# A change to a kernel

A Trainium2 kernel in raw Bass. Each change is traced through the code before it is run; then its result is given, and at the end why.

## The inputs

From the reference program:

~~~python
D_MODEL = 2048
BATCH = 1
SEQ = 512
DEPTH = 1
CHUNK = 64
HEAD_DIM = 128
SWA_Q_HEADS = 8
SWA_KV_HEADS = 2
SWA_GROUP = SWA_Q_HEADS // SWA_KV_HEADS
WINDOW = 128
WINDOW_CHUNKS = WINDOW // CHUNK
FOX_HEADS = 8
Q_BLOCK = 128
ROPE_THETA = 10000.0
D_FF = ((8 * D_MODEL // 3 + 255) // 256) * 256
EPS = 1e-6
NEG_INF = -1e30
SWA_Q_W = SWA_Q_HEADS * HEAD_DIM
SWA_KV_W = SWA_KV_HEADS * HEAD_DIM
FOX_W = FOX_HEADS * HEAD_DIM
IN_WIDTHS = (SWA_Q_W, SWA_KV_W, SWA_KV_W, FOX_W, FOX_W, FOX_W, FOX_HEADS, D_MODEL, D_MODEL)
IN_TOTAL = sum(IN_WIDTHS)
kernel_name = 'hybrid_swa_sink_fox_swiglu_adaln_block'
_drawn_inputs = setup_inputs
def setup_inputs(seed: int = 0) -> dict:
    key = jax.random.key(seed)
    ks = jax.random.split(key, 20)
    L, D = DEPTH, D_MODEL
    def nrm(k, shape, scale):
        return jax.random.normal(k, shape, jnp.float32) * scale
    return {
        'x': nrm(ks[0], (BATCH, SEQ, D), 1.0),
        'c': nrm(ks[1], (BATCH, D), 1.0),
        'w_ada': nrm(ks[2], (L, D, 6 * D), 0.5 * D ** -0.5),
        'b_ada': nrm(ks[3], (L, 6 * D), 0.01),
        'norm1_w': 1.0 + nrm(ks[4], (L, D), 0.02),
        'w_in': nrm(ks[5], (L, D, IN_TOTAL), D ** -0.5),
        'b_forget': 1.0 + nrm(ks[6], (L, FOX_HEADS), 0.5),
        'swa_q_norm_w': 1.0 + nrm(ks[7], (L, HEAD_DIM), 0.02),
        'swa_k_norm_w': 1.0 + nrm(ks[8], (L, HEAD_DIM), 0.02),
        'swa_sinks': nrm(ks[9], (L, SWA_Q_HEADS), 0.5),
        'fox_q_norm_w': 1.0 + nrm(ks[10], (L, HEAD_DIM), 0.02),
        'fox_k_norm_w': 1.0 + nrm(ks[11], (L, HEAD_DIM), 0.02),
        'w_o_swa': nrm(ks[12], (L, SWA_Q_W, D), SWA_Q_W ** -0.5),
        'w_o_fox': nrm(ks[13], (L, FOX_W, D), FOX_W ** -0.5),
        'w_out': nrm(ks[14], (L, D, D), D ** -0.5),
        'norm2_w': 1.0 + nrm(ks[15], (L, D), 0.02),
        'w_ffn_in': nrm(ks[16], (L, D, 2 * D_FF), D ** -0.5),
        'w_ffn_out': nrm(ks[17], (L, D_FF, D), D_FF ** -0.5),
    }
def setup_inputs(seed=0):
    import zlib
    import numpy as np
    out = dict(_drawn_inputs(seed))
    spreads = {}
    factors = {'b_ada': 5.848,
     'norm1_w': 8.0,
     'swa_q_norm_w': 8.0,
     'swa_k_norm_w': 8.0,
     'swa_sinks': 8.0,
     'fox_q_norm_w': 8.0,
     'fox_k_norm_w': 8.0,
     'norm2_w': 8.0}
    for name, (base, spread) in spreads.items():
        noise = np.random.default_rng([zlib.crc32(name.encode()), seed]).standard_normal(out[name].shape)
        drawn = base * np.exp(spread * noise) if base else spread * noise
        out[name] = __import__('jax').numpy.asarray(drawn.astype(out[name].dtype))
    for name, factor in factors.items():
        out[name] = (out[name] * factor).astype(out[name].dtype)
    return out
~~~

## The kernel

This version passes the check below. Parts that the changes do not touch are left out, as marked.

~~~python
from contextlib import ExitStack
import numpy as np
import concourse.bass as bass
from concourse import mybir
P = 128
ALU = mybir.AluOpType
ACT = mybir.ActivationFunctionType
F32 = mybir.dt.float32
F32R = mybir.dt.float32r
D = 2048
S = 512
TB = S // P
KD = D // P
DH = 128
# ... lines 15 to 31 left out
UK = 4
UN = 2 * P
RING = 4
LEAD = 3
GK = 2
G_N = KD // GK
RG = (4, 4, 4, 2, 2)
RG0 = (0, 4, 8, 12, 14)
R_SLOTS = 3
# ... lines 41 to 45 left out
C_R, C_N, C_I = B_R + B_N * (B_I - 1) + B_LAST, 4, D // UN
D_R, D_N, D_I = C_R + C_N * C_I, 8, D // UN // 2
E_R = D_R + D_N * D_I
STEP = KD // UK
# ... lines 50 to 54 left out
C_U = B_U + B_N * (B_I - 1) + B_LAST
D_U = C_U + 2 * C_N * C_I
HB = 2 * P
BLOCKS = 7
# ... lines 59 to 65 stand in the diff
    table = []
    for s in range(PAIRS):
        for g in range(PG):
            table.append((0, g, s, PAIRS))
    for g in range(PG, FG):
        for s in range(PAIRS):
            table.append((1, g, s, PAIRS))
# ... lines 73 to 80 stand in the diff
LAST_C = len(CHUNKS) - 1
Q_BASE = [sum(7 * g[3] for g in GROUPS[:i]) for i in range(NG)]
S_BASE = [sum(g[3] for g in GROUPS[:i]) for i in range(NG)]
STEPS = [(i, idx, d) for i in range(NG) for idx in range(7) for d in range(GROUPS[i][3])]
RING2 = 3
def step_no(i, idx, d):
    return Q_BASE[i] + idx * GROUPS[i][3] + d
def done_no(i, idx):
    return step_no(i, idx, GROUPS[i][3] - 1) + 1
ROWS0 = P + 3 * S + 2 * P
CONST_W = ROWS0 + 2 * S + HQ
def shape_constants():
    half = DH // 2
# ... lines 94 to 108 left out
def build_block(nc, x, c, w_ada, b_ada, norm1_w, w_in, b_forget, swa_q_norm_w, swa_k_norm_w,
                swa_sinks, fox_q_norm_w, fox_k_norm_w, w_o_swa, w_o_fox, w_out, norm2_w,
                w_ffn_in, w_ffn_out, consts, out):
    with ExitStack() as ctx:
        def sem(name):
            return ctx.enter_context(nc.semaphore(name))
        T = 4 * S
        arena_base = (nc.sbuf_base + 31) // 32 * 32
        arena_bytes = nc.sbuf_usable_end - arena_base
        def at(name, offset, cols, dt=F32):
            assert offset + 4 * cols <= arena_bytes, (name, offset, cols)
            return nc.alloc_sbuf_tensor_at(name, [P, cols], dt, offset=arena_base + offset)
        H = 0
        STORE = H + 2 * KD * T
        RAW = STORE + 36 * T
        WHI = RAW + RING * 4 * UK * UN
        WLO = WHI + RING * 4 * UK * UN
        SMALL = WLO + RING * 4 * UK * UN
        ONES = SMALL + 2400
        FORGET = ONES + 4 * P
# ... lines 129 to 157 left out
        mov = at("mov", H, PAIRS * 2 * CW, F32R)
        blocks_of = [at("blocks0", STORE + 24 * T, 8 * HB), at("blocks1", STORE + 28 * T, 8 * HB)]
        ht = at("ht", STORE + 32 * T, 2 * S)
        q12 = [at("q12_0", STORE + 34 * T, 2 * HB, F32R), at("q12_1", FORGET + 9 * T, 2 * HB, F32R)]
        u_stage = at("u_stage", STORE + 28 * T, 2 * CW, F32R)
        w_sum = [at("w_sum0", WHI + 14 * T, 4 * HB), at("w_sum1", FORGET + 7 * T, 4 * HB)]
# ... lines 164 to 179 stand in the diff
        small_all = at("small_all", SMALL, (ONES - SMALL) // 4)
        small, o = {}, 0
        for name, cols in (("ident", P), ("ones", P), ("mod", 6 * KD), ("bada", 6 * KD), ("vec", 52),
# ... lines 183 to 189 left out
        ident, ones, mod, bada, vec = (small[n] for n in ("ident", "ones", "mod", "bada", "vec"))
# ... lines 191 to 230 left out
        bank = [ctx.enter_context(nc.psum_tensor(f"bank{b}", [P, S], F32)) for b in range(8)]
        x_fm = nc.dram_tensor("x_fm", [KD, P, S], F32).ap()
        gate_fm = nc.dram_tensor("gate_fm", [2 * KD, P, S], F32).ap()
        y_fm = nc.dram_tensor("y_fm", [KD, P, S], F32).ap()
        u_fm = nc.dram_tensor("u_fm", [FG, BLOCKS, P, S], F32).ap()
        y_tm = nc.dram_tensor("y_tm", [TB, P, D], F32).ap()
        g2_row = nc.dram_tensor("g2_row", [1, D], F32).ap()
        raw_landed = [sem(f"raw_landed{s}") for s in range(RING)]
# ... lines 239 to 242 left out
        x_landed = [sem(f"x_landed{t}") for t in range(TB)]
        ones_set, vecs_turned, vecs_copied, cact_done = (
            sem("ones_set"), sem("vecs_turned"), sem("vecs_copied"), sem("cact_done"))
        chunk_landed = [sem(f"chunk_landed{j}") for j in range(R_SLOTS)]
        weights_ready = sem("weights_ready")
        g_landed = [sem("g_landed0"), sem("g_landed1")]
        x_squared, r_root, r_ready, diag_ready = (
            sem("x_squared"), sem("r_root"), sem("r_ready"), sem("diag_ready"))
        x_turned, xt_copied, xt_dve, x_spilled, xn_ready, xn_copied = (
            sem("x_turned"), sem("xt_copied"), sem("xt_dve"), sem("x_spilled"), sem("xn_ready"), sem("xn_copied"))
# ... lines 253 to 273 left out
        xr_landed = [sem("xr_landed0"), sem("xr_landed1")]
# ... lines 275 to 277 left out
        e_raw = [sem(f"e_raw{n}") for n in range(RING)]
        sums_done, hi_p, hi_s, lo_p, lo_s = sem("sums_done"), sem("hi_p"), sem("hi_s"), sem("lo_p"), sem("lo_s")
        e_unit, prod_done = sem("e_unit"), sem("prod_done")
        h2_blocks, h2_comb, h2_hi, q_ready = sem("h2_blocks"), sem("h2_comb"), sem("h2_hi"), sem("q_ready")
        ev_act, ev_dve = sem("ev_act"), sem("ev_dve")
        t_ready, h2_hi_t = sem("t_ready"), sem("h2_hi_t")
        sg_done, u_mul, u_comb, u_hi_done, u_ready, u_stored = (
# ... lines 285 to 291 stand in the diff
        w_oa_k = w_o_swa[0].rearrange("(t p) n -> p t n", p=P)
        w_of_k = w_o_fox[0].rearrange("(t p) n -> p t n", p=P)
# ... lines 294 to 297 left out
        out_tb = out[0].rearrange("(t p) n -> t p n", p=P)
        def tile(t, n, width=S):
            if isinstance(n, int):
                return t[:, n * width:(n + 1) * width]
            return t[:, bass.ds(n * width, width)]
# ... lines 303 to 310 left out
        after = {id(a): b for a, b in zip((ph_a, ph_b, ph_c), (ph_b, ph_c, ph_d))}
# ... lines 312 to 351 left out
        def chunk(c):
            w = RG[c // STEP] * P
            slot = c % R_SLOTS * RING * UK * UN
# ... lines 355 to 381 left out
        FIRST_SLOT = {1: 0, 2: 1, 4: 0, 5: 1, 6: 0, 7: 1}
        FIRST_AFTER = {3: 0, 4: 1, 5: 2, 6: 4, 7: 5}
# ... lines 384 to 405 stand in the diff
            if what == "t":
                return sums_done, n + d + 1
            if what == "r":
                return sums_done, n + steps + (d + 1 if d < steps - 1 else steps)
            if what == "q":
                return sums_done, n + 2 * steps + d + 1
            return sums_done, n + 3 * steps + d + 1
        def evicted(i, idx):
            first = sum(1 for g in GROUPS if g[0] == 0)
            if i < first and idx < 3:
                return ev_act, 2 * (FG - PG) + 2 * (3 * i + idx + 1)
# ... lines 417 to 431 stand in the diff
        swa_blocks = [list(range(max(qb - 1, 0), qb + 1)) for qb in range(TB)]
        def starts(blocks):
# ... lines 434 to 444 left out
        def _(sp):
            sp.dma_start(ident[:], consts[:, 0:P]).then_inc(const_landed, 16)
# ... lines 447 to 462 left out
            def load_first(p):
                k0 = p * GK
# ... lines 465 to 530 left out
            for v, (part, g, s, steps) in enumerate(UNITS):
                if v >= RING:
                    sp.wait_ge(lo_p, v - RING + 1)
                    if v - RING >= V0:
                        sp.wait_ge(sums_done, 3 * (v - RING - V0 + 1))
                dst = e_raw_slot(v).rearrange("p (k n) -> p k n", k=2)
                for half, c0 in enumerate((DFF + g * HB, g * HB)):
                    sp.dma_start(dst[:, :, half * HB:(half + 1) * HB],
                                 w_fi_k[:, 2 * s:2 * s + 2, c0:c0 + HB]).then_inc(e_raw[v % RING], 16)
            def load_w(i, d, k, n, dst, got):
# ... lines 541 to 591 stand in the diff
                if ks[0] == 0:
                    pe.wait_ge(lo_done, r + 1)
                whi, wlo = unit(w_hi, slot), unit(w_lo, slot)
                for k in ks:
                    if ready is not None:
                        pe.wait_ge(ready, reads(k0 + k))
                    for t, b in enumerate(banks):
# ... lines 599 to 603 left out
                        mm = nc.tensor.matmul(bank[b][:], lhsT=wlo[:, cols], rhs=xh, start=False, stop=last_k)
                if ks[-1] == UK - 1:
                    mm.then_inc(unit_done, 1)
            def cols_of_step(s):
                pe.wait_ge(ada_summed, s + 3)
                pe.wait_ge(col_copied, s + 1)
                for t in range(2):
                    mm = nc.tensor.matmul(bank[4][:, t:t + 1], lhsT=ada_sum[:, t * P:(t + 1) * P],
# ... lines 612 to 839 left out
            def plain_unit(v, g, s):
# ... lines 841 to 843 left out
                for k in range(2):
                    for part in range(2):
                        for t in range(2):
# ... lines 847 to 858 left out
                            else:
# ... lines 860 to 864 left out
                                mm = nc.tensor.matmul(b[:], lhsT=wl, rhs=later[0], start=False, stop=last,
# ... lines 866 to 869 left out
            for v, (part, g, s, steps) in enumerate(UNITS):
# ... lines 871 to 880 left out
                for idx, (bk, wb, qb) in enumerate(products):
# ... lines 882 to 884 left out
                    for t in range(2):
# ... lines 886 to 892 left out
                        mm = nc.tensor.matmul(dst, lhsT=wl, rhs=xh, start=False, stop=last, skip_group_check=True)
                    if last and idx < BLOCKS - 1:
# ... lines 895 to 902 stand in the diff
                        pe.wait_ge(ev_act, 2 * e + 1 + idx)
# ... lines 904 to 943 stand in the diff
                    x = piece(2 * d + s, u_piece)
# ... lines 945 to 951 stand in the diff
                        mm = nc.tensor.matmul(dst, lhsT=xl, rhs=tile(wh, s), start=False, stop=last, skip_group_check=True)
                mm.then_inc(e_unit, 1)
        @block.scalar
        def _(act):
            def split(ph, i, j, last):
                at_ = ahead(ph, i, j, last)
                if at_ is None:
                    return
                r, slot, use = numbers(*at_)
                act.wait_ge(raw_landed[slot], use * 32 + 32)
                act.wait_ge(unit_done, r - RING + 1)
                ws = numbers(at_[0], 0, at_[2])[0] % RING
                view = [unit(t, s) for t, s in ((w_raw, slot), (w_hi, ws))]
                nc.scalar.activation(view[1], view[0], ACT.Copy).then_inc(hi_done, 1)
# ... lines 966 to 1260 left out
            def evict(g):
# ... lines 1262 to 1265 left out
                nc.scalar.activation(blk(b0, 0, 2), bank[4][:], ACT.Copy).then_inc(ev_act, 1)
# ... lines 1267 to 1270 left out
            def u_high(g):
                act.wait_ge(u_comb, 3 * g + 3)
                if g == 0:
                    act.wait_ge(t_ready, PAIRS)
                else:
                    act.wait_ge(u_stored, 16 * g)
                nc.scalar.activation(u_stage[:].rearrange("p (b h n) -> p b h n", b=BLOCKS, h=2)[:, :, 0, :],
                                     blk(b0, 1, 7).rearrange("p (b n) -> p b n", b=BLOCKS), ACT.Copy).then_inc(u_hi_done, 1)
            def high_2(q):
# ... lines 1280 to 1287 stand in the diff
                    act.wait_ge(e_unit, NV + q - RING2 + 1)
                elif q == 1:
                    act.wait_ge(lo_s, NV - V0)
                else:
                    act.wait_ge(e_unit, NV - 2 if q == 0 else NV - 1)
                nc.scalar.activation(hi_ring[q % RING2][:], source[:], ACT.Copy).then_inc(hi_p, 1)
# ... lines 1294 to 1316 stand in the diff
            for s in range(PAIRS):
                high_p(2 * s + 2)
                if s + 1 < PAIRS:
# ... lines 1320 to 1348 left out
            for q, (i, idx, d) in enumerate(STEPS):
                if q >= RING2:
                    high_2(q)
                if q == RING2:
                    silu(FG - 1)
                if q == RING2 + 3:
# ... lines 1355 to 1362 stand in the diff
            def split(ph, i, j, last):
                at_ = ahead(ph, i, j, last)
                if at_ is None:
                    return
                r, slot, use = numbers(*at_)
# ... lines 1368 to 1370 left out
                v.tensor_tensor(lo, raw, hi.bitcast(F32), ALU.subtract).then_inc(lo_done, 1)
# ... lines 1372 to 1716 left out
            def evict(g, w):
# ... lines 1718 to 1731 left out
                v.tensor_tensor(c21, bank[3][:], c21, ALU.add).then_inc(ev_dve, 1)
                dve.wait_ge(e_unit, w + 1)
                dve.wait_ge(ev_dve, 7 * (g - PG) + 4)
                v.tensor_tensor(c12, bank[2][:], c12, ALU.subtract).then_inc(ev_dve, 1)
            def u_product(g):
                dve.wait_ge(ev_dve, 7 * (g - PG) + 6)
                for t in range(2):
                    dve.wait_ge(sg_done, 2 * g + t + 1)
                    dst = blk(b0, 2 - 2 * t, 2)
                    v.tensor_tensor(dst, blk(b0, 4 + 2 * t, 2), dst, ALU.mult).then_inc(u_mul, 1)
            def u_low(g):
                dve.wait_ge(u_hi_done, g + 1)
                stage = u_stage[:].rearrange("p (b h n) -> p b h n", b=BLOCKS, h=2)
                v.tensor_tensor(stage[:, :, 1, :], blk(b0, 1, 7).rearrange("p (b n) -> p b n", b=BLOCKS),
# ... lines 1746 to 1752 stand in the diff
            def form_t(i, d):
                dve.wait_ge(lo_p, NV + step_no(i, 0, d) + 1)
                dve.wait_ge(*y_landed_2(i, d))
# ... lines 1756 to 1801 stand in the diff
            low_p(1)
            h2_low(0)
            for s in range(PAIRS - 1):
# ... lines 1805 to 1831 left out
            for w in range(V0, NV):
# ... lines 1833 to 1860 left out
                g = ends(w - 4)
                if g is not None and 0 < g < FG:
                    u_low(g)
            for q, (i, idx, d) in enumerate(STEPS):
                last_d = GROUPS[i][3] - 1
                if q >= RING2:
                    low_2(q)
                if q == RING2:
                    u_product(FG - 1)
                    form_t(0, 0)
                    form_t(0, 1)
                if q == RING2 + 1:
                    dve.wait_ge(u_mul, 2 * FG)
                    comb_first(b0, u_comb, 3 * (FG - 1))
                if idx == 0 and d and q >= RING2:
                    form_t(i, d - 1)
# ... lines 1877 to 1885 left out
                if q == RING2 + 3:
                    u_low(FG - 1)
                if idx == 2:
# ... lines 1889 to 1900 stand in the diff
            g = nc.gpsimd
            pool.sem_inc(ada_summed, 2 + ADA0_STEPS)
# ... lines 1903 to 1912 left out
            def add_halves(s, accs, s_set):
                pool.wait_ge(ada_mac, s * (STEP * UK) + STEP * UK)
# ... lines 1915 to 1931 left out
            c0 = P + 2 * S
# ... lines 1933 to 1971 left out
            def residuals(i, last):
                for q in range(2):
                    pool.wait_ge(x2_done, 4 * i + 2 * q + 2)
                    pool.dma_start(xr[:, 2 * q * S:(2 * q + 2) * S].rearrange("p (k s) -> p k s", k=2),
                                   x_fm[bass.ds(4 * i + 2 * q, 2)].rearrange("k p s -> p k s")
                                   ).then_inc(xr_landed[q], 16)
                for q in range(2):
# ... lines 1979 to 1983 left out
                    pool.dma_start(y_fm[bass.ds(2 * d, 2)].rearrange("k p s -> p k s"),
                                   x2[:, bass.ds(2 * d * S, 2 * S)].rearrange("p (k s) -> p k s", k=2)
                                   ).then_inc(y_spilled, 16)
# ... lines 1987 to 2005 stand in the diff
                               u_stage[:].bitcast(F32).rearrange("p (b n) -> p b n", b=BLOCKS)).then_inc(u_stored, 16)
# ... lines 2007 to 2079 stand in the diff
def kernel(**inputs):
    import concourse.bacc as bacc
# ... lines 2082 to 2095 left out
~~~

## The check

Each version is built for the chip and then run in the instruction-level simulator with its race detector on. The run must end, and the outputs must be finite and agree with the reference within bounds. A version can fail by a data race, a semaphore race, a deadlock, NaN or inf, wrong values, a read of memory that it has not written, or a refusal by the build. The simulator fills memory that was never written with NaN and refuses most reads of bytes that still belong to an earlier tile.

## Change 1, to the kernel above

~~~diff
--- before.py
+++ after.py
@@ -59,7 +59,7 @@
 CW = BLOCKS * HB
 PAIRS = KD // 2
 FG = DFF // HB
-CHUNKS = (8, 8, 6)
+CHUNKS = (6, 8, 8)
 PG = 2
 V0 = PG * PAIRS
 def ffn_units():
@@ -73,8 +73,11 @@
     return table
 UNITS = ffn_units()
 NV = len(UNITS)
-assert sum(CHUNKS) == FG and CHUNKS[0] == PAIRS and all(n % 2 == 0 for n in CHUNKS)
-PRODUCTS = ((1, "b11", "a"), (3, "t", "c"), (5, "r", "a"), (2, "b21", "b"), (4, "q", "a"), (6, "b22", "c"), (0, "n", "a"))
+assert sum(CHUNKS) == FG and max(CHUNKS) == PAIRS and all(n % 2 == 0 for n in CHUNKS)
+PRODUCTS = ((1, "b11", "a"), (3, "t", "c"), (5, "r", "a"), (6, "b22", "c"), (4, "q", "a"), (2, "b21", "b"), (0, "n", "a"))
+Y11, Y22, Y12, Y21 = range(4)
+ADDED = {0: Y11, 1: Y22, 2: Y12, 3: Y12, 4: Y22, 5: Y11, 6: Y21}
+LAST_OF = {Y12: 3, Y22: 4, Y11: 5, Y21: 6}
 OG = D // (2 * S)
 GROUPS = [(c, n, sum(CHUNKS[:c]), CHUNKS[c] // 2) for c in range(len(CHUNKS)) for n in range(OG)]
 NG = len(GROUPS)
@@ -164,16 +167,14 @@
         w_slot = [at("w_slot0", WHI, 2 * CW, F32R), at("w_slot1", WHI + 7 * T, 2 * CW, F32R),
                   at("w_slot2", FORGET, 2 * CW, F32R)]
         xw = [at(f"xw{d}", RAW + 2 * d * T, 2 * S) for d in range(4)]
-        yw = [at(f"yw{d}", FORGET + (4 + 2 * d) * T if d < 3 else WHI, 2 * S) for d in range(4)]
-        zw = [at(f"zw{d}", (WHI + 2 * T, WHI + 4 * T, STORE + 24 * T, STORE + 26 * T)[d], 2 * S) for d in range(4)]
-        ww = [at(f"ww{d}", STORE + (32 + 2 * d) * T, 2 * S) for d in range(2)]
+        yw = [at(f"yw{d}", FORGET + (4 + 2 * d) * T if d < 3 else STORE + 24 * T, 2 * S) for d in range(4)]
+        zw = [at(f"zw{d}", WHI + 2 * d * T if d < 3 else STORE + 26 * T, 2 * S) for d in range(4)]
         hi_ring = [at(f"hi_ring{d}", (WHI + 8 * T, WHI + 12 * T, FORGET)[d], 2 * S, F32R) for d in range(RING2)]
         lo_ring = [at(f"lo_ring{d}", (WHI + 10 * T, WHI + 14 * T, FORGET + 2 * T)[d], 2 * S, F32R) for d in range(RING2)]
         y_t = [at(f"y_t{d}", (WHI + 6 * T, STORE + 28 * T, STORE + 30 * T)[d], 2 * S) for d in range(3)]
-        g2b = at("g2b", H + 42 * T, D)
-        x2t = [at(f"x2t{d}", H + (46 + 2 * d) * T, 2 * S) for d in range(4)]
-        scaled = at("scaled", H + 54 * T, 2 * S)
-        x2f = [at("x2f0", RAW + 6 * T, 2 * S), at("x2f1", WHI, 2 * S)]
+        x2f = at("x2f", STORE + 32 * T, 2 * S)
+        g2b = [at(f"g2b{d}", STORE + (34 + d) * T, S) for d in range(2)]
+        scaled = yw[0]
         xr = at("xr", STORE + 24 * T, 4 * S)
         sq2 = at("sq2", STORE + 28 * T, 2 * S)
         sumsq = at("sumsq", STORE + 30 * T, S)
@@ -285,7 +286,7 @@
             sem("sg_done"), sem("u_mul"), sem("u_comb"), sem("u_hi_done"), sem("u_ready"), sem("u_stored"))
         mov_landed = [sem(f"mov_landed{n}") for n in range(PAIRS)]
         y_landed = [sem(f"y_landed{n}") for n in range(3)]
-        mov_rest, y_stored, g2_moved = sem("mov_rest"), [sem(f"y_stored{n}") for n in range(3)], sem("g2_moved")
+        y_stored, g2_out, g2_got = [sem(f"y_stored{n}") for n in range(3)], sem("g2_out"), sem("g2_got")
         gate_mul, gated, last_steps, out_stored = sem("gate_mul"), sem("gated"), sem("last_steps"), sem("out_stored")
         w_in_k = w_in[0].rearrange("(t p) n -> p t n", p=P)
         w_ada_k = w_ada[0].rearrange("(t p) n -> p t n", p=P)
@@ -384,22 +385,22 @@
         NORM_BANKS = (0, 1, 2, 3, 5, 6, 7)
         COLS_AMONG = {3: 1, 7: 2, 10: 3, 13: 4}
         FILL = (18, 4, 7, 0, 0)
-        TOKENS = (TB // 2, 0, TB // 2, 0)
-        Y_COLS = (0, 1, 1, 0)
+        TOKENS = {Y11: TB // 2, Y22: 0, Y12: TB // 2, Y21: 0}
+        Y_COLS = {Y11: 0, Y22: 1, Y12: 1, Y21: 0}
         PAIR_A, PAIR_B, PAIR_C = ((7, 0), (3, 2)), (5, 1), (6, 4)
         def pair(i, name):
             return {"a": PAIR_A[i % 2], "b": PAIR_B, "c": PAIR_C}[name]
         def piece(s, q):
             return mov[:, s * 2 * CW + q * 2 * HB:s * 2 * CW + (q + 1) * 2 * HB]
         def x_landed_2(i, d):
-            return e_raw[d], 32 * NV // RING + 16 * (i + 1)
+            before = sum(1 for g in GROUPS[:i] if g[3] > d)
+            return e_raw[d], 32 * NV // RING + 16 * (before + 1)
         def y_landed_2(i, d):
-            return raw_landed[d], 32 * ((D_U + 2 * D_N * D_I) // RING) + 16 * (i + 1)
-        def z_landed_2(i, d):
-            return x_landed[d], 16 * (i + 2)
-        def w_landed_2(i, d):
-            m = S_BASE[i] + d
-            return g_landed[m % 2], 32 * (G_N // 2) + 16 * (m // 2 + 1)
+            before = sum(1 for g in GROUPS[:i] if g[3] > d)
+            return raw_landed[d], 32 * ((D_U + 2 * D_N * D_I) // RING) + 16 * (before + 1)
+        def z_landed_2(i, d, half):
+            before = sum(1 for g in GROUPS[:i] if g[3] > d)
+            return x_landed[d], 16 * (2 * before + half + 2)
         def formed(i, what, d):
             n = 3 * (NV - V0) + 4 * S_BASE[i]
             steps = GROUPS[i][3]
@@ -417,15 +418,33 @@
             if i < first:
                 return ev_dve, 7 * (FG - PG) + 2 * (4 * i + idx - 2)
             return ev_dve, 7 * (FG - PG) + 2 * (4 * first + 7 * (i - first) + idx + 1)
-        def y_place(r, dram):
-            i, e = divmod(r, 4)
+        def y_place(i, e, dram):
             n0 = (GROUPS[i][1] * 2 + Y_COLS[e]) * S
             return dram[TOKENS[e]:TOKENS[e] + 2, :, n0:n0 + S].rearrange("t p n -> p t n")
-        def landed_no(r):
-            return 16 * (r // 3 - (3, 3, 2)[r % 3] + 1)
-        def gated_no(r):
-            m = r - 4 * (NG - OG)
-            return m + 1 if m < 4 * OG - 2 else {4 * OG - 1: 4 * OG - 1, 4 * OG - 2: 4 * OG}[m]
+        def y_slot(i, e):
+            if e in (Y12, Y21):
+                return 2, 2 * i + (e == Y21)
+            return (i + (e == Y22)) % 2, i
+        def y_at(i, e):
+            return y_t[y_slot(i, e)[0]]
+        def y_free(i, e):
+            slot, use = y_slot(i, e)
+            return y_stored[slot], 16 * use
+        def y_got(i, e):
+            slot, use = y_slot(i, e)
+            return y_landed[slot], 16 * (use - (2 * OG if slot == 2 else OG) + 1)
+        def gated_no(i, e):
+            return 4 * (i - NG + OG) + (Y12, Y22, Y11, Y21).index(e) + 1
+        def turns(i, idx, d):
+            if i == NG - 1 and (idx, d) == (6, GROUPS[i][3] - 1):
+                return [(i, Y21)]
+            if d:
+                return []
+            if i == NG - 1 and idx == 0:
+                return [(i - 1, Y21)]
+            return [(i, e) for e, at_ in ((Y12, 3), (Y22, 4), (Y11, 6)) if idx == at_]
+        def residual_got(i, e):
+            return chunk_landed[0], 32 * len(range(0, STEP * len(RG), R_SLOTS)) + 16 * gated_no(i, e)
         def two(t):
             return t[:].rearrange("p (t n) -> p t n", t=2)
         fox_blocks = [list(range(qb + 1)) for qb in range(TB)]
@@ -541,51 +560,47 @@
                 c, g, p0, steps = GROUPS[i]
                 t0, c0 = 2 * (p0 + 2 * d) + k, (2 * g + n) * S
                 sp.dma_start(two(dst), w_fo_k[:, t0:t0 + 3:2, c0:c0 + S]).then_inc(got, 16)
-            def load_b21(i, d):
-                m = S_BASE[i] + d
-                if m >= 2:
-                    before = (i, d - 2) if d >= 2 else (i - 1, GROUPS[i - 1][3] - 2 + d)
-                    sp.wait_ge(*formed(before[0], "n", before[1]))
-                elif m == 0:
-                    sp.wait_ge(u_stored, 16 * FG)
-                load_w(i, d, 1, 0, ww[m % 2], g_landed[m % 2])
-            for d in range(4):
+            def load_b21(i):
+                for d in range(GROUPS[i][3]):
+                    sp.wait_ge(lo_p, NV + step_no(i, 3, d) + 1)
+                    load_w(i, d, 1, 0, zw[d], x_landed[d])
+            for d in range(GROUPS[0][3]):
                 sp.wait_ge(lo_p, NV - RING + d + 1)
                 sp.wait_ge(sums_done, 3 * (NV - RING + d - V0 + 1))
                 load_w(0, d, 0, 0, xw[d], e_raw[d])
-            for d in range(4):
-                if d in (0, 3):
-                    sp.wait_ge(e_unit, NV - 1 if d == 0 else NV)
+            sp.wait_ge(e_unit, NV - 1)
+            for d in range(GROUPS[0][3]):
                 load_w(0, d, 0, 1, yw[d], raw_landed[d])
-            for d in range(4):
-                if d == 2:
+            sp.wait_ge(e_unit, NV)
+            for d in range(GROUPS[0][3]):
+                load_w(0, d, 1, 1, zw[d], x_landed[d])
+            load_b21(0)
+            for i in range(1, NG):
+                new = range(GROUPS[i - 1][3], GROUPS[i][3])
+                if new:
                     sp.wait_ge(u_ready, FG)
-                load_w(0, d, 1, 1, zw[d], x_landed[d])
-            load_b21(0, 0)
-            load_b21(0, 1)
-            for i in range(NG):
-                for d in range(2, GROUPS[i][3]):
-                    load_b21(i, d)
-                if i + 1 == NG:
-                    break
-                for d in range(GROUPS[i + 1][3]):
-                    sp.wait_ge(lo_p, NV + step_no(i, 4, d) + 1)
-                    load_w(i + 1, d, 0, 1, yw[d], raw_landed[d])
-                for d in range(GROUPS[i + 1][3]):
-                    sp.wait_ge(lo_p, NV + step_no(i, 5, d) + 1)
-                    load_w(i + 1, d, 1, 1, zw[d], x_landed[d])
-                for d in range(GROUPS[i + 1][3]):
-                    sp.wait_ge(lo_p, NV + step_no(i, 6, d) + 1)
-                    load_w(i + 1, d, 0, 0, xw[d], e_raw[d])
-                for d in range(2):
-                    load_b21(i + 1, d)
-            c0 = (GROUPS[NG - 1][1] * 2 + Y_COLS[3]) * S
+                    sp.wait_ge(lo_p, NV)
+                    sp.wait_ge(sums_done, 3 * (NV - V0))
+                for d in range(GROUPS[i][3]):
+                    if d not in new:
+                        sp.wait_ge(lo_p, NV + step_no(i - 1, 4, d) + 1)
+                    load_w(i, d, 0, 1, yw[d], raw_landed[d])
+                for d in range(GROUPS[i][3]):
+                    if d not in new:
+                        sp.wait_ge(*formed(i - 1, "n", d))
+                    load_w(i, d, 1, 1, zw[d], x_landed[d])
+                for d in range(GROUPS[i][3]):
+                    if d not in new:
+                        sp.wait_ge(lo_p, NV + step_no(i - 1, 6, d) + 1)
+                    load_w(i, d, 0, 0, xw[d], e_raw[d])
+                load_b21(i)
+            c0 = (GROUPS[NG - 1][1] * 2 + Y_COLS[Y21]) * S
             for t in range(2):
                 sp.wait_ge(last_steps, 3 + t)
-                sp.dma_start(out_tb[TOKENS[3] + t][:, c0:c0 + S], tile(y_t[(4 * NG - 1) % 3], t)).then_inc(out_stored, 16)
+                sp.dma_start(out_tb[TOKENS[Y21] + t][:, c0:c0 + S], tile(y_at(NG - 1, Y21), t)).then_inc(out_stored, 16)
             sp.wait_ge(out_stored, 16 * 2)
-            for d in range(3):
-                sp.wait_ge(y_stored[d], 16 * len(range(d, 4 * NG - 1, 3)))
+            for slot, uses in enumerate((NG, NG, 2 * NG - 1)):
+                sp.wait_ge(y_stored[slot], 16 * uses)
         @block.tensor
         def _(pe):
             def gemm(r, slot, hi, lo, k0, banks, first, last, ready=None, reads=None, ks=range(UK)):
@@ -895,8 +910,8 @@
                         mm.then_inc(prod_done, 1)
                 mm.then_inc(e_unit, 1)
             def banks_free(i, idx):
-                if idx in (2, 4, 5, 6):
-                    pe.wait_ge(*evicted(i, {2: 0, 4: 2, 5: 1, 6: 4}[idx]))
+                if idx in (2, 3, 4, 6):
+                    pe.wait_ge(*evicted(i, {2: 0, 3: 1, 4: 2, 6: 4}[idx]))
                 elif i == 0:
                     e = FG - 1 - PG
                     if idx < 2:
@@ -904,40 +919,47 @@
                     if idx:
                         pe.wait_ge(ev_dve, 7 * e + (3 if idx == 1 else 2))
                 elif idx:
-                    pe.wait_ge(*evicted(i - 1, {1: 5, 3: 3}[idx]))
+                    pe.wait_ge(*evicted(i - 1, {1: 3, 5: 5}[idx]))
+                    if idx == 5 and GROUPS[i][0] == LAST_C:
+                        pe.wait_ge(gated, gated_no(i, Y12))
                 elif i == 1:
                     pe.wait_ge(ev_dve, 7 * (FG - PG))
                 else:
                     pe.wait_ge(*evicted(i - 2, 6))
                     if i == NG - 1:
-                        pe.wait_ge(xt_copied, 2 * TB + 4)
+                        pe.wait_ge(gated, gated_no(i - 1, Y11))
+            def spare(i, e):
+                return PAIR_B if e in (Y12, Y21) else PAIR_A[(i + 1) % 2]
             def turn_residual(i, e):
-                m = 4 * (i - NG + OG) + e
-                spare = PAIR_A[(i + 1) % 2]
-                if e == 0:
+                if e == Y12:
+                    pe.wait_ge(*evicted(i - 1, 5))
+                    if i > NG - OG:
+                        pe.wait_ge(gated, gated_no(i - 1, Y21))
+                elif e == Y22:
                     pe.wait_ge(*evicted(i - 1, 6))
+                elif e == Y11:
+                    pe.wait_ge(gated, gated_no(i, Y22))
                 else:
-                    pe.wait_ge(xt_copied, 2 * TB + m)
-                pe.wait_ge(xr_landed[m % 2], 16 * (D_I + m // 2 + 1))
+                    pe.wait_ge(*evicted(i, 5))
+                pe.wait_ge(*residual_got(i, e))
                 for t in range(2):
                     for k in range(4):
-                        mm = nc.tensor.transpose(bank[spare[t]][:, k * P:(k + 1) * P],
-                                                 x2f[m % 2][:, k * HB + t * P:k * HB + (t + 1) * P], ident[:])
+                        mm = nc.tensor.transpose(bank[spare(i, e)[t]][:, k * P:(k + 1) * P],
+                                                 x2f[:, k * HB + t * P:k * HB + (t + 1) * P], ident[:])
                 mm.then_inc(x_turned, 1)
             for q, (i, idx, d) in enumerate(STEPS):
                 c, n, p0, steps = GROUPS[i]
                 u_piece, _, name = PRODUCTS[idx]
+                if c == LAST_C:
+                    for j, e in turns(i, idx, d):
+                        turn_residual(j, e)
                 if d == 0:
                     banks_free(i, idx)
-                    if c > 0 and n == 0:
-                        pe.wait_ge(mov_landed[idx], 16 * (c + 1))
-                    if c == LAST_C and 2 <= idx < 6:
-                        turn_residual(i, idx - 2)
+                    if c > 0 and n == 0 or i == 0 and idx >= 3:
+                        pe.wait_ge(mov_landed[idx], 16 * (c + (1 if idx < 3 else 2)))
                 if i == 0 and idx == 0:
                     pe.wait_ge(mov_landed[2 * d], 16)
                     pe.wait_ge(mov_landed[2 * d + 1], 16)
-                if i == 0 and idx == 1 and d == steps - 1:
-                    pe.wait_ge(mov_rest, 32)
                 pe.wait_ge(lo_p, NV + q + 1)
                 wh, wl = hi_ring[q % RING2], lo_ring[q % RING2]
                 for s in range(2):
@@ -945,7 +967,7 @@
                     for t in range(2):
                         xh, xl = x[:, t * P:(t + 1) * P], x[:, HB + t * P:HB + (t + 1) * P]
                         dst = bank[pair(i, name)[t]][:]
-                        first = d == 0 and s == 0 and idx in (0, 1, 3)
+                        first = d == 0 and s == 0 and idx in (0, 1, 5)
                         last = d == steps - 1 and s == 1
                         nc.tensor.matmul(dst, lhsT=xh, rhs=tile(wh, s), start=first, stop=False, skip_group_check=True)
                         nc.tensor.matmul(dst, lhsT=xh, rhs=tile(wl, s), start=False, stop=False, skip_group_check=True)
@@ -1280,8 +1302,8 @@
                 i, idx, d = STEPS[q]
                 m = S_BASE[i] + d
                 source, ready = {"b11": (xw[d], x_landed_2(i, d)), "t": (xw[d], formed(i, "t", d)),
-                                 "r": (xw[d], formed(i, "r", d)), "b21": (ww[m % 2], w_landed_2(i, d)),
-                                 "q": (yw[d], formed(i, "q", d)), "b22": (zw[d], z_landed_2(i, d)),
+                                 "r": (xw[d], formed(i, "r", d)), "b21": (zw[d], z_landed_2(i, d, 1)),
+                                 "q": (yw[d], formed(i, "q", d)), "b22": (zw[d], z_landed_2(i, d, 0)),
                                  "n": (xw[d], formed(i, "n", d))}[PRODUCTS[idx][1]]
                 act.wait_ge(*ready)
                 if q >= RING2:
@@ -1294,23 +1316,24 @@
             def begin_y(i, idx):
                 if GROUPS[i][0] or idx >= 3:
                     return
-                r = 4 * i + (0, 1, 2)[idx]
                 act.wait_ge(e_unit, NV + done_no(i, idx))
-                if r >= 3:
-                    act.wait_ge(y_stored[r % 3], 16 * (r // 3))
-                elif r:
+                if i:
+                    act.wait_ge(*y_free(i, ADDED[idx]))
+                elif idx:
                     act.wait_ge(u_stored, 16 * FG)
                 for t in range(2):
-                    nc.scalar.activation(tile(y_t[r % 3], t), bank[pair(i, PRODUCTS[idx][2])[t]][:], ACT.Copy
+                    nc.scalar.activation(tile(y_at(i, ADDED[idx]), t), bank[pair(i, PRODUCTS[idx][2])[t]][:], ACT.Copy
                                          ).then_inc(ev_act, 1)
-            def copy_residual(i, e):
-                m = 4 * (i - NG + OG) + e
-                act.wait_ge(x_turned, 4 * TB + m + 1)
-                if m >= 4:
-                    act.wait_ge(gated, m - 3)
-                for t in range(2):
-                    op = nc.scalar.activation(tile(x2t[m % 4], t), bank[PAIR_A[(i + 1) % 2][t]][:], ACT.Copy)
-                op.then_inc(xt_copied, 1)
+            def load_residual(i, e):
+                n = gated_no(i, e)
+                if n == 1:
+                    act.wait_ge(u_stored, 16 * FG)
+                else:
+                    act.wait_ge(x_turned, 4 * TB + n - 1)
+                k0 = (GROUPS[i][1] * 2 + Y_COLS[e]) * 4
+                act.dma_start(x2f[:].rearrange("p (k n) -> p k n", k=4),
+                              y_fm[k0:k0 + 4, :, TOKENS[e] * P:TOKENS[e] * P + HB].rearrange("k p n -> p k n")
+                              ).then_inc(residual_got(i, e)[0], 16)
             high_p(1)
             h2_block(0)
             h2_high(0)
@@ -1355,8 +1378,13 @@
                     u_high(FG - 1)
                 if d == 2 and (idx or i):
                     begin_y(*((i, idx - 1) if idx else (i - 1, 6)))
-                if GROUPS[i][0] == LAST_C and d == 0 and idx >= 3:
-                    copy_residual(i, idx - 3)
+                if i == NG - OG and idx == 0 and d == 0:
+                    load_residual(i, Y12)
+                if GROUPS[i][0] == LAST_C and d == GROUPS[i][3] - 1:
+                    for j, e in turns(i, idx, 0):
+                        n = gated_no(j, e)
+                        if n < 4 * OG:
+                            load_residual(NG - OG + n // 4, (Y12, Y22, Y11, Y21)[n % 4])
         @block.vector
         def _(dve):
             v = nc.vector
@@ -1746,7 +1774,7 @@
                                 stage[:, :, 0, :].bitcast(F32), ALU.subtract).then_inc(u_ready, 1)
             def low_2(q):
                 i, idx, d = STEPS[q]
-                source = {"b21": ww[(S_BASE[i] + d) % 2], "q": yw[d], "b22": zw[d]}.get(PRODUCTS[idx][1], xw[d])
+                source = {"b21": zw[d], "q": yw[d], "b22": zw[d]}.get(PRODUCTS[idx][1], xw[d])
                 dve.wait_ge(hi_p, NV + q + 1)
                 v.tensor_tensor(lo_ring[q % RING2][:], source[:], hi_ring[q % RING2][:].bitcast(F32), ALU.subtract
                                 ).then_inc(lo_p, 1)
@@ -1756,46 +1784,58 @@
                 v.tensor_tensor(xw[d][:], yw[d][:], xw[d][:], ALU.subtract).then_inc(sums_done, 1)
             def form_r(i, d):
                 dve.wait_ge(lo_p, NV + step_no(i, 1, d) + 1)
-                dve.wait_ge(*z_landed_2(i, d))
+                dve.wait_ge(*z_landed_2(i, d, 0))
                 v.tensor_tensor(xw[d][:], zw[d][:], xw[d][:], ALU.add).then_inc(sums_done, 1)
             def form_q(i, d):
                 dve.wait_ge(*formed(i, "t", d))
                 v.tensor_tensor(yw[d][:], zw[d][:], yw[d][:], ALU.add).then_inc(sums_done, 1)
             def form_n(i, d):
-                dve.wait_ge(lo_p, NV + step_no(i, 3, d) + 1)
-                v.tensor_tensor(xw[d][:], ww[(S_BASE[i] + d) % 2][:], xw[d][:], ALU.subtract).then_inc(sums_done, 1)
+                dve.wait_ge(lo_p, NV + step_no(i, 5, d) + 1)
+                v.tensor_tensor(xw[d][:], zw[d][:], xw[d][:], ALU.subtract).then_inc(sums_done, 1)
             def add_y(i, idx):
-                e = {0: 0, 1: 1, 2: 2, 3: 0, 4: 1, 5: 2, 6: 3}[idx]
-                r, c = 4 * i + e, GROUPS[i][0]
+                e, c = ADDED[idx], GROUPS[i][0]
                 if c == 0 and idx < 3:
                     return
                 dve.wait_ge(e_unit, NV + done_no(i, idx))
-                if c == 0 and idx < 6:
-                    dve.wait_ge(*evicted(i, e))
-                elif c == 0:
-                    if r >= 3:
-                        dve.wait_ge(y_stored[r % 3], 16 * (r // 3))
-                elif idx in (0, 1, 2, 6):
-                    dve.wait_ge(y_landed[r % 3], landed_no(r))
+                if idx in (3, 4, 5):
+                    dve.wait_ge(*evicted(i, {3: 2, 4: 1, 5: 0}[idx]))
+                elif c:
+                    dve.wait_ge(*y_got(i, e))
                 else:
-                    dve.wait_ge(*evicted(i, e))
+                    dve.wait_ge(*y_free(i, e))
                 for t in range(2):
-                    y, src = tile(y_t[r % 3], t), bank[pair(i, PRODUCTS[idx][2])[t]][:]
+                    y, src = tile(y_at(i, e), t), bank[pair(i, PRODUCTS[idx][2])[t]][:]
                     if c == 0 and idx == 6:
                         v.tensor_copy(y, src).then_inc(ev_dve, 1)
                     else:
                         v.tensor_tensor(y, src, y, ALU.add).then_inc(ev_dve, 1)
+            def gate_2(i, e):
+                if (i, e) == (NG - 1, Y21):
+                    dve.wait_ge(*y_got(i, e))
+                else:
+                    dve.wait_ge(*evicted(i, LAST_OF[e]))
+                dve.wait_ge(g2_got, 16 * (2 * (i - NG + OG) + Y_COLS[e] + 1))
+                v.tensor_tensor(two(y_at(i, e)), two(y_at(i, e)), g2b[Y_COLS[e]][:, None, :].to_broadcast([P, 2, S]),
+                                ALU.mult).then_inc(gate_mul, 1)
+            def add_residual(i, e):
+                dve.wait_ge(gate_mul, gated_no(i, e))
+                dve.wait_ge(x_turned, 4 * TB + gated_no(i, e))
+                for t in range(2):
+                    b = (PAIR_B if e in (Y12, Y21) else PAIR_A[(i + 1) % 2])[t]
+                    op = v.tensor_tensor(tile(y_at(i, e), t), bank[b][:], tile(y_at(i, e), t), ALU.add)
+                op.then_inc(gated, 1)
             def add_last():
                 i = NG - 1
-                g2 = g2b[:, (GROUPS[i][1] * 2 + Y_COLS[3]) * S:(GROUPS[i][1] * 2 + Y_COLS[3] + 1) * S]
+                add_residual(i, Y11)
+                gate_2(i, Y21)
+                add_residual(i, Y21)
                 dve.wait_ge(e_unit, NV + done_no(i, 6))
-                dve.wait_ge(g2_moved, 32)
                 for t in range(2):
-                    v.tensor_tensor(tile(scaled, t), bank[pair(i, "a")[t]][:], g2, ALU.mult).then_inc(last_steps, 1)
-                dve.wait_ge(gated, gated_no(4 * NG - 1))
+                    v.tensor_tensor(tile(scaled, t), bank[pair(i, "a")[t]][:], g2b[0][:], ALU.mult).then_inc(last_steps, 1)
+                dve.wait_ge(gated, gated_no(i, Y21))
                 for t in range(2):
                     dve.wait_ge(last_steps, t + 1)
-                    y = tile(y_t[(4 * NG - 1) % 3], t)
+                    y = tile(y_at(i, Y21), t)
                     v.tensor_tensor(y, tile(scaled, t), y, ALU.add).then_inc(last_steps, 1)
             h2_scale(0, 0)
             h2_scale(0, 1)
@@ -1889,12 +1929,18 @@
                     if d == 0:
                         form_r(i, last_d)
                     form_q(i, d)
-                if idx == 3 and d:
+                if idx == 5 and d:
                     form_n(i, d - 1)
-                if idx == 4 and d == 0:
+                if idx == 6 and d == 0:
                     form_n(i, last_d)
-                if d == 2 and (idx or i):
-                    add_y(*((i, idx - 1) if idx else (i - 1, 6)))
+                j, before = (i, idx - 1) if idx else (i - 1, 6)
+                if d == 2 and j >= 0:
+                    add_y(j, before)
+                if j >= 0 and GROUPS[j][0] == LAST_C and before >= 3 and d == last_d:
+                    gate_2(j, ADDED[before])
+                j, before = (i, idx - 2) if idx >= 2 else (i - 1, idx + 5)
+                if j >= 0 and GROUPS[j][0] == LAST_C and before >= 3 and d == 0:
+                    add_residual(j, ADDED[before])
             add_last()
         @block.gpsimd
         def _(pool):
@@ -1987,19 +2033,16 @@
             each(pool, D_I, residuals)
             pool.wait_ge(mod_ready, 3 * KD + 1)
             pool.dma_start(g2_row.rearrange("a (k p) -> p (a k)", p=P), mod[:, 5 * KD:6 * KD],
-                           allow_slow_non_contiguous=True).then_inc(g2_moved, 16)
+                           allow_slow_non_contiguous=True).then_inc(g2_out, 16)
             def load_first_mov(s):
                 pool.wait_ge(e_unit, NV - PAIRS + s + 1)
                 dst = mov[:, s * 2 * CW:(s + 1) * 2 * CW].bitcast(F32).rearrange("p (b n) -> p b n", b=BLOCKS)
                 src = u_fm[s].rearrange("b p n -> p b n")
-                if s < PAIRS - 1:
-                    pool.dma_start(dst, src).then_inc(mov_landed[s], 16)
-                else:
-                    b = PRODUCTS[0][0]
-                    pool.dma_start(dst[:, b:b + 1], src[:, b:b + 1]).then_inc(mov_landed[s], 16)
-                    for k in range(b):
-                        pool.dma_start(dst[:, k:k + 1], src[:, k:k + 1]).then_inc(mov_rest, 16)
-                    pool.dma_start(dst[:, b + 1:BLOCKS], src[:, b + 1:BLOCKS]).then_inc(mov_rest, 16)
+                pool.dma_start(dst[:, 1:6:2], src[:, 1:6:2]).then_inc(mov_landed[s], 16)
+            def load_mov(c, idx):
+                size, p0, b = CHUNKS[c], sum(CHUNKS[:c]), PRODUCTS[idx][0]
+                dst = mov[:, 0:size * 2 * CW].bitcast(F32).rearrange("p (s b n) -> p s b n", s=size, b=BLOCKS)[:, :, b, :]
+                pool.dma_start(dst, u_fm[p0:p0 + size, b].rearrange("s p n -> p s n")).then_inc(mov_landed[idx], 16)
             def store_u(k):
                 pool.wait_ge(u_ready, k + 1)
                 pool.dma_start(u_fm[k].rearrange("b p n -> p b n"),
@@ -2007,73 +2050,45 @@
             for k in range(FG - 2):
                 store_u(k)
             pool.wait_ge(u_stored, 16 * CHUNKS[0])
-            for s in range(PAIRS):
+            for s in range(CHUNKS[0]):
                 load_first_mov(s)
                 if s == 3:
                     store_u(FG - 2)
+            pool.wait_ge(e_unit, NV)
+            load_mov(0, 3)
+            load_mov(0, 4)
             store_u(FG - 1)
-            def load_y(r):
-                if r >= 4 * NG:
+            load_mov(0, 5)
+            load_mov(0, 6)
+            def load_y(i, e):
+                if i >= NG:
                     return
-                pool.wait_ge(y_stored[r % 3], 16 * (r // 3))
-                if GROUPS[r // 4][0]:
-                    pool.dma_start(two(y_t[r % 3]), y_place(r, y_tm)).then_inc(y_landed[r % 3], 16)
-            def load_mov(c, idx):
-                size, p0, b = CHUNKS[c], sum(CHUNKS[:c]), PRODUCTS[idx][0]
-                pool.wait_ge(e_unit, NV + done_no(OG * c - 1, idx))
-                dst = mov[:, 0:size * 2 * CW].bitcast(F32).rearrange("p (s b n) -> p s b n", s=size, b=BLOCKS)[:, :, b, :]
-                pool.dma_start(dst, u_fm[p0:p0 + size, b].rearrange("s p n -> p s n")).then_inc(mov_landed[idx], 16)
-            def load_residual(m):
-                if m >= 4 * OG:
-                    return
-                r = 4 * (NG - OG) + m
-                i, e = divmod(r, 4)
-                if m >= 2:
-                    pool.wait_ge(x_turned, 4 * TB + m - 1)
-                k0 = (GROUPS[i][1] * 2 + Y_COLS[e]) * 4
-                pool.dma_start(x2f[m % 2][:].rearrange("p (k n) -> p k n", k=4),
-                               y_fm[k0:k0 + 4, :, TOKENS[e] * P:TOKENS[e] * P + HB].rearrange("k p n -> p k n")
-                               ).then_inc(xr_landed[m % 2], 16)
-            def scale_add(r):
-                i, e = divmod(r, 4)
-                m, last = r - 4 * (NG - OG), r == 4 * NG - 1
-                n0 = (GROUPS[i][1] * 2 + Y_COLS[e]) * S
-                if last:
-                    pool.wait_ge(y_landed[r % 3], landed_no(r))
-                else:
-                    pool.wait_ge(*evicted(i, 3 + e))
-                pool.wait_ge(g2_moved, 32)
-                y = two(y_t[r % 3])
-                nc.gpsimd.tensor_tensor(y, y, g2b[:, n0:n0 + S][:, None, :].to_broadcast([P, 2, S]), ALU.mult
-                                        ).then_inc(gate_mul, 1)
-                pool.wait_ge(xt_copied, 2 * TB + m + 1)
-                pool.wait_ge(gate_mul, gated_no(r))
-                nc.gpsimd.tensor_tensor(y, y, two(x2t[m % 4]), ALU.add).then_inc(gated, 1)
+                pool.wait_ge(*y_free(i, e))
+                if GROUPS[i][0]:
+                    pool.dma_start(two(y_at(i, e)), y_place(i, e, y_tm)).then_inc(y_got(i, e)[0], 16)
+            def load_g2(i, half):
+                n0 = (GROUPS[i][1] * 2 + half) * S
+                pool.dma_start(g2b[half][:], g2_row[:, n0:n0 + S].to_broadcast([P, S])).then_inc(g2_got, 16)
+            pool.wait_ge(g2_out, 16)
+            for half in range(2):
+                load_g2(NG - OG, half)
             for i, (c, n, p0, steps) in enumerate(GROUPS):
-                if c == LAST_C and n == 0:
-                    pool.wait_ge(g2_moved, 16)
-                    pool.wait_ge(lo_p, NV + step_no(i - 1, 6, 3) + 1)
-                    pool.dma_start(g2b[:], g2_row.to_broadcast([P, D])).then_inc(g2_moved, 16)
-                    load_residual(0)
-                    load_residual(1)
                 for idx in range(7):
                     if n == OG - 1 and c < LAST_C:
+                        pool.wait_ge(e_unit, NV + done_no(i, idx))
                         load_mov(c + 1, idx)
-                    if c == LAST_C and 2 <= idx <= 5:
-                        load_residual(4 * (i - NG + OG) + idx)
-                    r = 4 * i + idx - 3
-                    if idx < 3 or r == 4 * NG - 1:
+                    e = ADDED[idx]
+                    if idx < 3 or (i, e) == (NG - 1, Y21):
                         continue
                     if c < LAST_C:
                         pool.wait_ge(*evicted(i, idx))
-                        pool.dma_start(y_place(r, y_tm), two(y_t[r % 3])).then_inc(y_stored[r % 3], 16)
+                        pool.dma_start(y_place(i, e, y_tm), two(y_at(i, e))).then_inc(y_free(i, e)[0], 16)
                     else:
-                        if r == 4 * NG - 2:
-                            scale_add(4 * NG - 1)
-                        scale_add(r)
-                        pool.wait_ge(gated, gated_no(r))
-                        pool.dma_start(y_place(r, out_tb), two(y_t[r % 3])).then_inc(y_stored[r % 3], 16)
-                    load_y(r + 3)
+                        pool.wait_ge(gated, gated_no(i, e))
+                        pool.dma_start(y_place(i, e, out_tb), two(y_at(i, e))).then_inc(y_free(i, e)[0], 16)
+                    load_y(*{Y12: (i, Y21), Y22: (i + 1, Y11), Y11: (i + 1, Y22), Y21: (i + 1, Y12)}[e])
+                    if c == LAST_C and n + 1 < OG and e in (Y22, Y21):
+                        load_g2(i + 1, Y_COLS[e])
 _INS = ["x", "c", "w_ada", "b_ada", "norm1_w", "w_in", "b_forget", "swa_q_norm_w", "swa_k_norm_w",
         "swa_sinks", "fox_q_norm_w", "fox_k_norm_w", "w_o_swa", "w_o_fox", "w_out", "norm2_w",
         "w_ffn_in", "w_ffn_out"]
~~~

### Trace

1. Diff inventory, in order.
- `CHUNKS` becomes (6, 8, 8). `PRODUCTS` is reordered, with block 6 at idx 3 and block 2 at idx 5. `ADDED` and `LAST_OF` are new.
- SBUF: `yw[3]` and `zw[0]` to `zw[2]` move and `ww` goes. `x2f` is at STORE+32T, `g2b` at STORE+34T and +35T, and `scaled` is `yw[0]`.
- Semaphores: `mov_rest` and `g2_moved` go; `g2_out` and `g2_got` come.
- Count helpers: `*_landed_2`, `y_slot`, `y_free`, `y_got`, `gated_no`, `turns`, `residual_got`.
- SP: weight loads are rewritten around `load_b21(i)`.
- PE: `banks_free`, `turn_residual`, the `mov_landed` waits and the `first` set change.
- ACT: sources in `high_2`, `begin_y`, and `load_residual` as a DMA.
- DVE: `low_2`, `form_n`, `add_y`, `gate_2`, `add_residual`, `add_last`.
- Pool: first loads of `mov` shrink to blocks 1, 3, 5; `load_mov(0, 3..6)` and `load_g2` are added; the closing loop changes.

2. Sizes. KD = 16, PAIRS = 8, DFF = 5632, FG = 22, OG = 2 and NG = 6. Steps per group are 3, 3, 4, 4, 4, 4. S_BASE is 0, 3, 6, 10, 14, 18 and Q_BASE is 0, 21, 42, 70, 98, 126. NV = 176 and V0 = 16. The assertion holds: 22 = FG, and the maximum 8 = PAIRS.

3. Loads with `d = 3`. Do the counts skip groups 0 and 1? `before = sum(1 for g in GROUPS[:i] if g[3] > d)` gives 0 at i = 2, so `x_landed_2(2, 3)` is 32·176/4 + 16 = 1424, the first extra load on `e_raw[3]`. For d = 0 at i = 2 it is 1408 + 48. `z_landed_2(0, d, 0)` is 32 and half 1 is 48, against the one earlier 16 that the old `16 * (i + 2)` implied. These counts agree.

4. New bytes for d = 3. `yw[3]` (STORE+24T..26T) and `zw[3]` (26T..28T) lie on `blocks0`. SP waits `u_ready` FG, and `u_low(FG-1)` is the last printed reader of `blocks0`. `xw[3]` lies on raw slot 3, and `lo_p` NV with `sums_done` 480 follow its readers. No overlap is left open there.

5. `zw` reuse. `load_b21` waits `lo_p` at step (i, 3, d), the low half of b22, whose subtraction follows the ACT high half through `hi_p`. `form_q` read `zw[d]` earlier on DVE, during idx 2. The reload for the next group waits `formed(i - 1, "n", d)`, the last reader. This closes.

6. Accumulation banks. Pair a takes products 0, 2, 4, 6; pair b takes idx 5 alone; pair c takes idx 1 and 3. Setting `first` at idx 0, 1, 5 starts each bank pair once per group, and idx 2, 3, 4, 6 add after `evicted` for idx 0, 1, 2, 4. That is consistent with the Trainium skill's PSUM page on `first_mm`.

7. First loads of `mov`, group 0. `for s in range(CHUNKS[0])` runs s = 0..5. Each call does `pool.dma_start(dst[:, 1:6:2], src[:, 1:6:2]).then_inc(mov_landed[s], 16)`, which brings blocks 1, 3, 5 for idx 0, 1, 2. Then come `load_mov(0, 3)`, `(0, 4)`, `store_u(FG - 1)`, `(0, 5)`, `(0, 6)`, which bring blocks 6, 4, 2, 0 and each raise `mov_landed[idx]` by 16. The bytes are complete for group 0.

8. Does each wait count the increments made by then? PE has `if c > 0 and n == 0 or i == 0 and idx >= 3:` followed by `pe.wait_ge(mov_landed[idx], 16 * (c + (1 if idx < 3 else 2)))`. In group 0, c = 0, so idx 3, 4, 5, 6 each wait for 32.
- idx 3: 16 from s = 3 and 16 from `load_mov(0, 3)`, 32 in all.
- idx 4: s = 4 and `load_mov(0, 4)`, 32.
- idx 5: s = 5 and `load_mov(0, 5)`, 32.
- idx 6: there is no s = 6, because the loop stops at 5. Only `load_mov(0, 6)` counts, giving 16 against 32.

9. Can anything else raise `mov_landed[6]` before that wait? The next increment is `load_mov(c + 1, idx)` at i = 1 (n = OG - 1), idx = 6. Before it Pool executes `pool.wait_ge(e_unit, NV + done_no(i, idx))`. `done_no(1, 6)` is Q_BASE[1] + 6·3 + 2 + 1 = 42, so Pool needs `e_unit` 218. PE's wait stands at i = 0, idx = 6, d = 0, which is q = 18, with at most `e_unit` 176 + 18 = 194 posted. PE needs the 32 to go on, and Pool needs PE to go on. In the old text, s ran to 7 and idx 6 was first waited on at c = 1 with 32, so those printed increments made the old count exact. The old sum leaves no room for an unseen extra 16. The cycle is met on every schedule that reaches q = 18.

10. A second question on the same semaphores: can two increments meet one wait? `mov_landed[3]` takes 16 from `load_first_mov(3)` and 16 from `load_mov(0, 3)`. Between them Pool waits only on `e_unit`, never on the first landing. PE waits `mov_landed[3]` ≥ 16 at q = 1 and `mov_landed[4]` ≥ 16 at q = 2, while the second loads may go out from `e_unit` 176. The Trainium skill's DMA page warns that two DMAs in flight on one semaphore can fill each other's count. So this is a possible semaphore race, dependent on whether the earlier load is still in flight. For index 5 the second load follows `u_ready` 22, which comes after ACT has passed `high_2(6)`, hence after `e_unit` 180 and PE's wait at q = 2; that one is ordered.

11. `g2b[0]`, STORE+34T..35T. `u_stage` spans 28T..35T, so its last block shares those bytes. `store_u(FG - 1)` reads them; then Pool issues two `mov` loads, waits `g2_out` 16 and calls `load_g2(4, 0)`, which writes them. No wait on `u_stored` 16·22 stands between. ACT's `load_residual` does wait on it for `x2f`, but that is another queue and another buffer. The Trainium skill states that the same queue does not order a DMA's completion. This is a possible data race, late enough to need `u_ready` 22 (around q = 6).

12. Remaining places, briefly. `g2_got`: the first use (Y12, column 1) waits 32, both loads, and in group 5 it waits 64, again both. `turns` order Y12, Y22, Y11, Y21 matches `gated_no`. `add_residual` reads one PSUM and one SBUF tensor on VectorE, which is legal.

13. Forecast. The surest fault is the count at idx 6 of group 0: PE waits for 32 on `mov_landed[6]`, only 16 can arrive, and the next 16 lies behind PE's own progress. The overlaps in steps 10 and 11 come earlier in the program but depend on what is still in flight or on how strictly same-queue DMAs are judged. A hang is expected, with a semaphore race on `mov_landed[3]` and `[4]` as the main alternative.

Verdict before the run: it deadlocks (chance of passing: 3 in 100).

### Result

The version failed with a semaphore race.

~~~text
SemaphoreRace: Pool (I-26065) increments semaphore 232:mov_landed3 from 16 to 32 and is not ordered after PE (I-15701)'s wait for it >= 16, which can be met by Pool (I-26057) (incremented it to 16) and also by this update: on hardware the wait may pass after either.
~~~

## Trying a fix

Step 10 found it: PE's wait for 16 on `mov_landed[3]` races Pool's second increment. Pool must see the first landing before reusing indices 3 to 5. Step 8 needs mending too, step 11's possible race gets a wait as a precaution, and at q = 3 DVE runs `low_2(3)` before the `form_t(0, 0)` it depends on.

~~~diff
--- before.py
+++ after.py
@@ -957,5 +957,5 @@
                     banks_free(i, idx)
                     if c > 0 and n == 0 or i == 0 and idx >= 3:
-                        pe.wait_ge(mov_landed[idx], 16 * (c + (1 if idx < 3 else 2)))
+                        pe.wait_ge(mov_landed[idx], 16 * (c + (1 if idx < 3 or idx >= CHUNKS[0] else 2)))
                 if i == 0 and idx == 0:
                     pe.wait_ge(mov_landed[2 * d], 16)
@@ -1904,10 +1904,11 @@
             for q, (i, idx, d) in enumerate(STEPS):
                 last_d = GROUPS[i][3] - 1
+                if q == RING2:
+                    form_t(0, 0)
+                    form_t(0, 1)
                 if q >= RING2:
                     low_2(q)
                 if q == RING2:
                     u_product(FG - 1)
-                    form_t(0, 0)
-                    form_t(0, 1)
                 if q == RING2 + 1:
                     dve.wait_ge(u_mul, 2 * FG)
@@ -2056,4 +2057,6 @@
                     store_u(FG - 2)
             pool.wait_ge(e_unit, NV)
+            for s in range(3, CHUNKS[0]):
+                pool.wait_ge(mov_landed[s], 16)
             load_mov(0, 3)
             load_mov(0, 4)
@@ -2071,4 +2074,5 @@
                 pool.dma_start(g2b[half][:], g2_row[:, n0:n0 + S].to_broadcast([P, S])).then_inc(g2_got, 16)
             pool.wait_ge(g2_out, 16)
+            pool.wait_ge(u_stored, 16 * FG)
             for half in range(2):
                 load_g2(NG - OG, half)
~~~

Each second increment of `mov_landed[3]` to `[5]` now follows the first, which PE's wait counted; idx 6 waits for 16, then 32 and 48. `g2b[0]` is written after the last `u_stage` store. With three steps q = 3 is product t, so `high_2(3)` needs `form_t(0, 0)` before `low_2(3)`; the hoisted calls need only earlier low halves and `yw`. Left-out DVE lines, likely forming the last t, and ACT's ordering after the `y_fm` spills remain the risks. Chance of passing: 66 in 100.

The patched version passed the check.

The run confirms the hunks only together, not each alone, and not on a chip. The patch cures the race: Pool sees each first load land before it reuses the semaphore. The wait on `mov_landed[5]` is more order than needed, as step 10 had found index 5 ordered. Given up is the overlap of blocks 6 and 4 with first loads in flight, and of `load_g2` with the last `u_stage` store.

## Why change 1 failed

For a wait for at least a count, as settled from the tools' source, an uncounted DMA increment must be ordered after the wait or after the increments that it counted. Before the change `load_mov` waited `NV + done_no(OG * c - 1, idx)`, past PE's waits in group 0.

With both loads in flight, their increments together can meet PE's wait before the first load has fully landed, and PE could then multiply old bytes.

The trace in hindsight. Step 10 found the reported pair, but steps 10 and 13 left it as a mere possibility. The missing order alone decides it, whatever is in flight. Step 10's "Between them Pool waits only on `e_unit`" is also false: `store_u(FG - 2)`, called after s = 3, waits `u_ready` 21 there, though no printed line places that count after PE's wait at q = 1.

Step 9's cycle at q = 18 would not have been reached: no step traced DVE at q = 3. With three steps in group 0, `STEPS[3]` is (0, 1, 0), whose source is `"t"`. ACT's `high_2(3)` waits `formed(0, "t", 0)`, while DVE's `low_2(3)`, which waits `hi_p` at NV + 4, stands before `form_t(0, 0)`. By the code that is a cycle, though no run was made to reach it. PE waits `lo_p` NV + 4 at q = 3 and would stop there. The patched version moves `form_t(0, 0)` ahead.

Step 8's shortfall on `mov_landed[6]` was right, and the patched version waits 16 there in group 0. Step 11's overlap on `g2b[0]` is closed by the wait on `u_stored`. On a chip the wait is sound too.

To carry over. When an increment is added to a semaphore and some wait for at least a count does not count it, check that the increment is ordered after that wait or after the increments that the wait counted. When the step count of a group shrinks, retrace the constants keyed to q, such as `q == RING2`.
